# A change to a kernel

A Trainium2 kernel in raw Bass. Each change is traced through the code before it is run; then its result is given, and at the end why.

## The inputs

From the reference program:

~~~python
D_MODEL = 1024
BATCH = 1
SEQ = 1024
DEPTH = 2
D_MIX = D_MODEL
DN_HEADS = 4
DN_DK = 128
DN_DV = 128
DN_CONV = 4
DN_CHUNK = 64
DN_WIDTH = DN_HEADS * DN_DV
DN_KEY_WIDTH = DN_HEADS * DN_DK
GLA_HEADS = 4
GLA_DK = 64
GLA_DV = 128
GLA_GATE_RANK = 16
GLA_TAU = 16.0
GLA_CHUNK = 16
GLA_WIDTH = GLA_HEADS * GLA_DV
GLA_KEY_WIDTH = GLA_HEADS * GLA_DK
IN_SIZES = (DN_KEY_WIDTH, DN_KEY_WIDTH, DN_WIDTH,
            DN_WIDTH,
            DN_HEADS, DN_HEADS,
            GLA_KEY_WIDTH, GLA_KEY_WIDTH, GLA_WIDTH,
            GLA_WIDTH,
            GLA_GATE_RANK)
D_IN_PROJ = 3 * 512 + 512 + 4 + 4 + 256 + 256 + 512 + 512 + 16
DEEPNORM_ALPHA = (2.0 * DEPTH) ** 0.25
DEEPNORM_BETA = (8.0 * DEPTH) ** -0.25
NORM_EPS = 1e-6
GRID_W = 64
N_HEADS = 16
HEAD_DIM = D_MODEL // N_HEADS
NA_ROWS = 8
NA_COLS = 16
NA_QCOLS = NA_COLS
NA_KCOLS = 2 * NA_COLS
GQA_KV_HEADS = 4
GQA_GROUP = N_HEADS // GQA_KV_HEADS
Q_BLOCK = 128
ROPE_THETA = 10000.0
N_GROUPS = 4
TOP_K = 2
def setup_inputs(seed=0):
    out = dict(first_inputs(seed))
    for name, value in second_inputs(seed + 1).items():
        if name != "x":
            out[name + "_2"] = value
    return out
def setup_inputs(seed=0):
    import zlib
    import numpy as np
    out = dict(_drawn_inputs(seed))
    spreads = {}
    factors = {'gla_gate_b': 3.873,
     'dn_norm_g': 7.421,
     'gla_norm_g': 6.919,
     'ada_b_2': 4.082,
     'na_rpb_2': 8.0,
     'gqa_q_norm_2': 33.707,
     'gqa_k_norm_2': 28.215,
     'moe_b_group_2': 8.0,
     'moe_b_expert_2': 6.409}
    for name, (base, spread) in spreads.items():
        noise = np.random.default_rng([zlib.crc32(name.encode()), seed]).standard_normal(out[name].shape)
        drawn = base * np.exp(spread * noise) if base else spread * noise
        out[name] = __import__('jax').numpy.asarray(drawn.astype(out[name].dtype))
    for name, factor in factors.items():
        out[name] = (out[name] * factor).astype(out[name].dtype)
    return out
~~~

## The kernel

This version passes the check below. Parts that the changes do not touch are left out, as marked.

~~~python
import itertools
import numpy as np
import concourse.bass as bass
from concourse import mybir
F32 = mybir.dt.float32
I32 = mybir.dt.int32
ALU = mybir.AluOpType
ACT = mybir.ActivationFunctionType
AX = mybir.AxisListType
P = 128
SEQ = 1024
D = 1024
NT = SEQ // P
NK = D // P
HALF = 512
DEPTH = 2
ALPHA = (2.0 * DEPTH) ** 0.25
# ... lines 18 to 22 left out
C_GQ = C_A + DN_HEADS
C_GK = C_GQ + GLA_HEADS * GLA_DK
C_GV = C_GK + GLA_HEADS * GLA_DK
C_GZ = C_GV + GLA_HEADS * GLA_DV
# ... lines 27 to 65 left out
class Steps:
    def __init__(self, engine, semaphore):
        self.engine, self.semaphore, self.count = engine, semaphore, 0
    def settle(self, instruction):
        self.count += 1
        instruction.then_inc(self.semaphore, 1)
        self.engine.wait_ge(self.semaphore, self.count)
def make_memory(nc):
# ... lines 74 to 76 left out
    m.sem = {name: nc.alloc_semaphore(name) for name in SEMAPHORES}
# ... lines 78 to 80 left out
    m.pool_dma = [{name: nc.alloc_semaphore(f"{name}_{l}") for name in
# ... lines 82 to 84 left out
    m.ps = nc.alloc_psum_tensor("ps", [P, 8, HALF], F32)
    m.const = sb("const", [P, K_WIDTH])
    m.x_tok = sb("x_tok", [P, NT, D])
    m.xT = sb("xT", [P, NK, SEQ])
    m.mixT = sb("mixT", [P, NK, SEQ])
    m.work = sb("work", [P, 20 * SEQ])
    return m
def ident(m, n=P):
    return m.const[0:n, K_IDENT:K_IDENT + n]
def ones(m, rows=P):
    return m.const[0:rows, K_ONES:K_ONES + P]
def banks(m, b, rows=P):
    return m.ps[0:rows, b:b + 2, :].rearrange("p b n -> p (b n)")
def chunks(ap):
    return ap.rearrange("p (c n) -> p c n", n=P)
# ... lines 100 to 103 left out
def load_inputs_stage(nc, m, x, constants, c):
    loaded_a, loaded_b, loaded_c = m.sem["loaded_a"], m.sem["loaded_b"], m.sem["loaded_c"]
# ... lines 106 to 131 left out
    m.cols, m.cols2 = sb("cols", [P, 64]), sb("cols2", [P, 64])
    m.stats, m.moments = sb("stats", [P, 2, 2, 6]), sb("moments", [P, NT, 2])
    m.mods = nc.dram_tensor("scratch_mods", [DEPTH, 6 * D], F32, kind="Internal").ap()
    m.gates, m.dest = sb("gates", [P, NT, TOP_K]), sb("dest", [P, TOP_K, NT], I32)
# ... lines 136 to 140 left out
    m.spare = sb("spare", [P, 3 * HALF + 2 * HD + 512])
    m.turned, m.rope_gain = m.spare[:, 0:3 * HALF], m.spare[:, 3 * HALF:]
# ... lines 143 to 181 left out
def halves(ap):
    return [ap[:, half * HALF:(half + 1) * HALF] for half in range(2)]
# ... lines 184 to 192 left out
def hybrid_buffers(m):
    b = Places()
    unit = [m.work[:, n * SEQ:(n + 1) * SEQ] for n in range(20)]
# ... lines 196 to 231 left out
def hybrid_stage(nc, m, l, a):
# ... lines 233 to 236 left out
    columns_turned, out_loaded, columns_ready = s["signal_11"], s["signal_12"], s["signal_13"]
# ... lines 238 to 240 left out
    convolved, silued, squared, rooted, normed = (s[f"signal_{n}"] for n in range(20, 25))
# ... lines 242 to 273 left out
    with nc.Block() as block:
        @block.sync
        def _(sp):
            def load_weight(i, column):
                load_columns(sp, b.w[i], a["w_in"][l], column, P, w_loaded[i])
            def load_rows(h):
                sp.dma_start(b.G_row, g_dram[h, :].partition_broadcast(P)).then_inc(G_loaded, 16)
                sp.dma_start(b.beta_row, g_dram[4 + h, :].partition_broadcast(P)).then_inc(beta_loaded, 16)
# ... lines 282 to 321 left out
            for job, kind in enumerate(JOBS[1:], 1):
# ... lines 323 to 333 left out
                else:
                    pair = job - DN_HEADS
                    columns = (C_GK + pair * P, C_GQ + pair * P, C_GZ + pair * 2 * P, C_GZ + pair * 2 * P + P,
# ... lines 337 to 698 left out
        def _(act):
# ... lines 700 to 702 left out
            def evict(job, name, dst):
                src, free = wait_filled(act, job, name)
                act.copy(dst, src).then_inc(free, 1)
            def delta_prologue(j):
# ... lines 707 to 731 left out
                for n, (name, r) in enumerate((("sum_k", b.root_k), ("sum_q", b.root_q))):
                    for half in range(2):
                        src, free = wait_filled(act, j, f"{name}{half}")
# ... lines 735 to 746 left out
            def gated_prologue(j):
# ... lines 748 to 757 left out
                for half in range(2):
                    src, free = wait_filled(act, j, f"q{half}")
# ... lines 760 to 894 left out
        def _(pool):
            st = Steps(pool, s["pool_step"])
# ... lines 897 to 947 left out
        def _(dve):
            st = Steps(dve, s["dve_step"])
# ... lines 950 to 960 left out
            def delta_prologue(j):
# ... lines 962 to 978 left out
                for half in range(2):
                    src, free = wait_filled(dve, j, f"kk{half}")
# ... lines 981 to 984 left out
                for half in range(2):
                    cols = slice(4 * half, 4 * half + 4)
                    src, free = wait_filled(dve, j, f"v_tok{half}")
# ... lines 988 to 990 left out
                for half in range(2):
                    cols = slice(4 * half, 4 * half + 4)
                    src, free = wait_filled(dve, j, f"k_tok{half}")
# ... lines 994 to 997 left out
                for half in range(2):
                    src, free = wait_filled(dve, j, f"qk{half}")
                    dve.tensor_tensor(halves(b.attnT[par])[half], src, halves(b.decay)[half], ALU.mult).then_inc(free, 1)
                    yield f"qk{half}"
            def gated_prologue(j):
                g = j - DN_HEADS
                for half in range(2):
                    src, free = wait_filled(dve, j, f"gate{half}")
# ... lines 1006 to 1033 left out
            def modulate(j, slot):
# ... lines 1035 to 1159 left out
            st.settle(dve.tensor_tensor(b.g_rows, b.g_rows, b.pos_a, ALU.add))
            st.settle(dve.tensor_scalar(b.g_rows, b.g_rows, m.a_log[32:36, :], -1.0, ALU.mult, ALU.mult))
# ... lines 1162 to 1164 left out
            st.settle(dve.tensor_copy(m.conv[:], m.ps[:, 2, 0:52]))
# ... lines 1166 to 1169 left out
            st.settle(dve.tensor_copy(m.G_col[:], m.ps[:, 3, 0:32].rearrange("p (c h) -> p h c", h=4)))
            dve.sem_inc(columns_ready, 1)
            dve.wait_ge(c_ready, 1)
            st.settle(dve.tensor_tensor(b.c_bg, b.c_bg, m.beta_col[:], ALU.mult))
            for _ in first:
                pass
            for j, kind in enumerate(JOBS):
                (delta_body if kind == DELTA else gated_body)(j, prologue(j + 1))
            mix(len(JOBS) - 1)
    end_stage(nc, m)
def load_rows(sp, rows, semaphore):
    for dst, src in rows:
        sp.dma_start(dst, src.partition_broadcast(P)).then_inc(semaphore, 16)
def load_out_weights(sp, m, w_out, semaphore):
# ... lines 1184 to 1217 stand in the diff
                                            src[:, (4 * half + k) * P:(4 * half + k + 1) * P], ident(m))
                    last.then_inc(turned, 1)
            for n, t in enumerate(order):
                if n >= 3:
                    pe.wait_ge(y_taken, n - 2)
                first = 0 if t == 0 else begun if t in part_of else 0
                for half in range(2):
                    for k in range(begun if t < BEGUN_TILES else 0, NK):
                        last = pe.matmul(m.ps[:, 2 * (n % 3) + half, :], m.mixT[:, k, t * P:(t + 1) * P],
                                         m.xT[:, k, half * HALF:(half + 1) * HALF],
                                         start=(k == first), stop=(k == NK - 1))
                last.then_inc(y_ready, 1)
                if n >= 2:
                    turn(n - 2)
            turn(NT - 2)
            turn(NT - 1)
        @block.scalar
# ... lines 1235 to 1244 stand in the diff
                act.wait_ge(var_ready, n + 1)
                act.activation(root, m.moments[:, t, 1:2], ACT.Ln, bias=eps[:]).then_inc(ln_ready, 1)
                act.wait_ge(ln_ready, n + 1)
                act.activation(root, root, ACT.Exp, scale=-0.5).then_inc(root_ready, 1)
                if n >= 2:
                    copy_out(n - 2)
                if x_store is not None:
                    act.wait_ge(x_done, n + 1)
                    act.dma_start(x_store[t * P:(t + 1) * P, :], m.x_tok[:, t, :]).then_inc(x_stored, 16)
            copy_out(NT - 2)
            copy_out(NT - 1)
            if x_store is not None:
                act.wait_ge(x_stored, 16 * NT)
# ... lines 1258 to 1263 stand in the diff
                dve.wait_ge(gate_ready, 1)
            for n, t in enumerate(order):
                x = m.x_tok[:, t, :]
                y_t = banks(m, 2 * (n % 3))
                if t in part_of:
                    dve.scalar_tensor_tensor(x, x, ALPHA, part_of[t], ALU.mult, ALU.add).then_inc(part_added, 1)
                dve.wait_ge(y_ready, n + 1)
                if gate is not None:
                    dve.tensor_tensor(y[n % 2], y_t, gate_row, ALU.mult).then_inc(y_gated, 1)
                    dve.wait_ge(y_gated, n + 1)
                    y_t = y[n % 2]
                if t in part_of:
                    dve.wait_ge(part_added, t)
                    dve.tensor_tensor(x, x, y_t, ALU.add).then_inc(y_taken, 1)
                else:
                    dve.scalar_tensor_tensor(x, x, ALPHA, y_t, ALU.mult, ALU.add).then_inc(y_taken, 1)
                dve.wait_ge(y_taken, n + 1)
                for half in range(2):
                    last = dve.bn_stats(m.stats[:, n % 2, half, :], x[:, half * HALF:(half + 1) * HALF])
                last.then_inc(stats_ready, 1)
                dve.wait_ge(stats_ready, n + 1)
# ... lines 1285 to 1304 stand in the diff
GRID = 64
NA_RHO = 14
def relative_bias(sp, m, a):
    s = m.sem
# ... lines 1309 to 1311 left out
    sp.dma_start(rows[:, :, 48:48 + 31], table).then_inc(s["loaded_c"], 16)
    sp.wait_ge(s["loaded_c"], 16)
    with sp.Fori(0, GRID) as i:
# ... lines 1315 to 1318 left out
def clear_overflow(sp, m):
# ... lines 1320 to 1324 left out
    sp.wait_ge(s["stored"], 16 * OVERFLOW)
NA_STEPS = NT * (D // P)
# ... lines 1327 to 1329 left out
def neighbourhood_stage(nc, m, a):
    s = m.sem
    loaded = s["loaded_a"], s["loaded_b"], s["loaded_c"]
# ... lines 1333 to 1355 left out
    with nc.Block() as block:
# ... lines 1357 to 1381 left out
        def _(pe):
# ... lines 1383 to 1445 left out
            def weigh(i):
                pair, t = divmod(i, NT)
                first, rows = neighbourhood_window(t)
                blocks = (rows + 1) // 2
                pe.wait_ge(copied_a, i + 1)
                pe.wait_ge(copied_b, i + 1)
                if t == 0:
                    pe.wait_ge(evicted, PIECES * (pair + 1))
                if i:
                    pe.wait_ge(finished, i)
                v_tok = v[pair % 2].rearrange("p (t n) -> p t n", t=NT)
                for b in range(blocks):
                    for head in range(2):
                        d = slice(64 * head, 64 * head + 64)
                        last = pe.matmul(m.ps[d, 5, 2 * P:3 * P], v_tok[:, first // 2 + b, d],
                                         probT[:, head, b * P:(b + 1) * P], start=(b == 0), stop=(b == blocks - 1))
                last.then_inc(weighed, 1)
# ... lines 1463 to 1476 left out
        def _(act):
            def evict(piece):
# ... lines 1479 to 1481 left out
                src = m.ps[:, 6 + j % 2, :]
# ... lines 1483 to 1606 left out
    for (dst, col, n), semaphore in zip(((slice(0, 4 * HD), g * 4 * HD, 4 * HD),
                                         (slice(4 * HD, 5 * HD), g * HD + D, HD),
                                         (slice(5 * HD, 6 * HD), g * HD + (D + KV_HEADS * HD), HD)), semaphores):
        load_columns(sp, w[:, :, dst], weights, col, n, semaphore)
def grouped_query_stage(nc, m, a):
    s = m.sem
    loaded, tables = s["loaded_a"], s["loaded_b"]
    (projected, evicted, squared, summed, rooted, roped, scored, found, exponent, inverted, normalised, turned_4,
     turned_5, copied_4, copied_5, weighed, finished) = (s[f"signal_{n}"] for n in range(17))
    scaled, v_ready = s["signal_17"], s["signal_18"]
# ... lines 1617 to 1628 left out
    with nc.Block() as block:
# ... lines 1630 to 1641 left out
        def _(pe):
# ... lines 1643 to 1690 left out
            def weigh(i):
                g = i // 16
                pe.wait_ge(copied_4, 2 * i + 2)
                pe.wait_ge(copied_5, 2 * i + 2)
                pe.wait_ge(v_ready, 2 * (g + 1))
                if i:
                    pe.wait_ge(finished, i)
                for b in range(NT):
                    for head in range(2):
                        last = pe.matmul(m.ps[64 * head:64 * head + 64, 6, 0:P], v[g % 2][:, b, :],
                                         probT[i % 2][head][b // 4][:, b % 4 * P:(b % 4 + 1) * P], start=(b == 0), stop=(b == NT - 1))
                last.then_inc(weighed, 1)
# ... lines 1703 to 1805 left out
        def _(pool):
            st = Steps(pool, s["pool_step"])
# ... lines 1808 to 1812 left out
        def _(dve):
# ... lines 1814 to 1840 left out
            st = Steps(dve, s["dve_step"])
# ... lines 1842 to 1868 left out
N_GROUPS, PER_GROUP, N_EXPERTS, D_EXPERT, TOP_K = 4, 8, 32, 512, 2
OVERFLOW = SEQ * TOP_K // P
N_BLOCKS = N_EXPERTS + OVERFLOW
ID_SHIFT = 64
ROUND_TO_P = 1.5 * 2.0 ** 23 * P
def out_route_stage(nc, m, l, a, ln_g, ln_b, gate, modulate, x_affine=None):
    s = m.sem
# ... lines 1876 to 1881 stand in the diff
        n = int(np.prod(shape))
        view = m.work[:, at[0]:at[0] + n]
        at[0] += n
        assert at[0] <= (12 if at is early else 5) * SEQ
        return view.rearrange("p (a b) -> p a b", b=shape[1]) if len(shape) == 2 else view
    w, bias, tokens_i, tokens, e_iota = (take(early, NK, NL), take(early, NL), take(early, NT).bitcast(I32), take(early, NT),
# ... lines 1888 to 1893 left out
    pairs = TOP_K * NT
# ... lines 1895 to 1897 left out
    blocks = take(late, pairs, N_BLOCKS)
    compare, ids = take(late, OVERFLOW, N_EXPERTS), take(late, OVERFLOW)
    places = m.work[:, 5 * SEQ:5 * SEQ + pairs * P].rearrange("p (a b) -> p a b", b=P)
    iota = m.const[:, K_IOTA:K_IOTA + P]
# ... lines 1902 to 1909 stand in the diff
        @block.sync
        def _(sp):
            if x_affine is not None:
# ... lines 1913 to 1918 stand in the diff
            load_rows(sp, [(bias[:, 0:N_GROUPS], a["moe_b_group_2"][l]), (bias[:, N_GROUPS:NL], a["moe_b_expert_2"][l])],
                      bias_loaded)
            for dst, src in ((experts.gate[0], a["moe_w_gate_2"]), (experts.up[0], a["moe_w_up_2"])):
                sp.dma_start(dst, src[l, 0].rearrange("(k p) n -> p k n", p=P)).then_inc(expert_loaded, 16)
            for t in range(NT):
                if t == NT - 1:
                    sp.wait_ge(y_ready, NT)
                    sp.dma_start(experts.down[0], a["moe_w_down_2"][l, 0].rearrange("(k p) n -> p k n", p=P)).then_inc(
                        expert_loaded, 16)
                sp.wait_ge(h_done, t + 1)
                sp.dma_start(m.h_dram[t * P:(t + 1) * P, :], h[t % 2]).then_inc(h_stored, 16)
                sp.wait_ge(h_stored, 16 * (t + 1))
            sp.wait_ge(expert_loaded, 48)
# ... lines 1932 to 1944 stand in the diff
                    pe.wait_ge(w_loaded, 32)
                pe.wait_ge(copied, 2 * t + 2)
                for k in range(NK):
                    last = pe.matmul(m.ps[:, 4, t * NL:(t + 1) * NL], m.mixT[:, k, t * P:(t + 1) * P], w[:, k, :],
                                     start=(k == 0), stop=(k == NK - 1))
                last.then_inc(logits_ready, 1)
            for t in range(NT):
                if t >= 2:
                    pe.wait_ge(y_taken, t - 1)
                for half in range(2):
                    for k in range(NK):
                        last = pe.matmul(m.ps[:, 2 * (t % 2) + half, :], m.mixT[:, k, t * P:(t + 1) * P],
                                         m.xT[:, k, half * HALF:(half + 1) * HALF],
                                         start=(k == 0), stop=(k == NK - 1))
                last.then_inc(y_ready, 1)
# ... lines 1960 to 1971 left out
                if i % NT == 0:
                    pe.wait_ge(placed, i // NT + 1)
                last = pe.matmul(m.ps[:, 0, 0:N_BLOCKS], places[:, i, :], blocks[:, i, :], start=(i == 0), stop=(i == pairs - 1))
            last.then_inc(slots_summed, 1)
# ... lines 1976 to 1985 stand in the diff
                act.wait_ge(var_ready, t + 1)
                act.activation(root, m.moments[:, t, 1:2], ACT.Ln, bias=m.eps5[:]).then_inc(ln_ready, 1)
                act.wait_ge(ln_ready, t + 1)
                act.activation(root, root, ACT.Exp, scale=-0.5).then_inc(root_ready, 1)
# ... lines 1990 to 1992 left out
            for n, part in enumerate((diff, e2)):
# ... lines 1994 to 1996 left out
        def _(pool):
            pool.iota(tokens_i, pattern=[[P, NT]], base=0, channel_multiplier=1).then_inc(tokens_made, 1)
            pool.wait_ge(slots_ready, 1)
            pool.wait_ge(h_stored, 16 * NT)
            pool.indirect_dma_start(experts.x[0], None, m.h_dram,
                                    bass.IndirectOffsetOnAxis(m.slots[:, 0:1], 0)).then_inc(gathered, 16)
            pool.wait_ge(gathered, 16)
        @block.vector
        def _(dve):
            st = Steps(dve, s["dve_step"])
            do = st.settle
            dve.memset(cum[:, 0, :], 0.0)
            dve.tensor_scalar(e_iota, iota[:, 0:N_EXPERTS], float(ID_SHIFT * (PER_GROUP + 1)), None, ALU.subtract)
            dve.wait_ge(tokens_made, 1)
            dve.tensor_copy(tokens, tokens_i)
            dve.wait_ge(gate_loaded, 16)
            dve.tensor_scalar(gate_row, gate_row, 1.0, None, ALU.add).then_inc(gate_ready, 1)
            dve.wait_ge(gate_ready, 1)
            if x_affine is not None:
                dve.wait_ge(x_rows_loaded, 32)
            for t in range(NT):
                x = m.x_tok[:, t, :]
                if x_affine is not None:
# ... lines 2020 to 2023 left out
                dve.wait_ge(y_ready, t + 1)
                dve.tensor_tensor(y[t % 2], banks(m, 2 * (t % 2)), gate_row, ALU.mult).then_inc(y_gated, 1)
                dve.wait_ge(y_gated, t + 1)
                dve.scalar_tensor_tensor(x, x, ALPHA, y[t % 2], ALU.mult, ALU.add).then_inc(y_taken, 1)
                dve.wait_ge(y_taken, t + 1)
                for half in range(2):
                    last = dve.bn_stats(m.stats[:, t % 2, half, :], x[:, half * HALF:(half + 1) * HALF])
                last.then_inc(stats_ready, 1)
                dve.wait_ge(stats_ready, t + 1)
# ... lines 2033 to 2046 stand in the diff
                dve.wait_ge(scaled, t + 1)
                dve.tensor_tensor(h[t % 2], h[t % 2], shift_row, ALU.add).then_inc(h_done, 1)
            def lowest(key, values, top):
                n = values.shape[2]
# ... lines 2051 to 2056 left out
            dve.wait_ge(h_done, NT)
            dve.wait_ge(logits_ready, NT)
            do(dve.tensor_tensor(logits, m.ps[:, 4, 0:NT * NL].rearrange("p (t n) -> p t n", t=NT),
                                 each_chunk(bias), ALU.add))
            do(dve.tensor_reduce(top_g, group_logits, AX.X, ALU.max))
            dve.tensor_tensor(diff, group_logits, top_g.to_broadcast([P, NT, N_GROUPS]), ALU.subtract).then_inc(exp_in, 1)
# ... lines 2063 to 2068 left out
            for c in range(TOP_K):
# ... lines 2070 to 2130 left out
    m.xT, m.mixT = m.mixT, m.xT
def expert_buffers(m, turned_place, other_place):
    here, other, work = (t.rearrange("p a n -> p (a n)") for t in (turned_place[:], other_place[:], m.work[:].unsqueeze(1)))
    k8 = lambda v: v.rearrange("p (k n) -> p k n", n=D_EXPERT)
    k4 = lambda v: v.rearrange("p (k n) -> p k n", n=D)
    unit = [work[:, n * SEQ:(n + 1) * SEQ] for n in range(20)]
# ... lines 2137 to 2143 left out
    b.gate_row, b.ln_rows = unit[8], unit[9:11]
    return b
def load_expert(sp, m, a, l, buffers, n, expert, semaphores):
    for dst, name, semaphore in zip((buffers.gate[n], buffers.up[n], buffers.down[n]), ("gate", "up", "down"), semaphores):
        sp.dma_start(dst, a[f"moe_w_{name}_2"][l, bass.ds(expert, 1)].rearrange("a (k p) n -> p (a k) n", p=P)).then_inc(
            semaphore, 16)
def expert_engines(nc, m, block, b, n_blocks, loaded, gathered):
    s = m.sem
    x_turned, x_copied, up_ready, silued, multiplied, y_ready, y_copied = (s[f"signal_{n}"] for n in range(7))
# ... lines 2153 to 2261 left out
def experts_stage(nc, m, a, l, gate, ln_rows=()):
# ... lines 2263 to 2265 left out
    x_turned, up_ready, y_ready, y_copied, tokens_ready = (s[f"signal_{n}"] for n in (0, 2, 5, 6, 7))
    gathered = (m.pool_dma[l]["gathered_a"], m.pool_dma[l]["gathered_b"])
    loads = [[s["loaded_a"], s["loaded_b"], s["loaded_d"]], [s[f"signal_{n}"] for n in (8, 9, 10)]]
    stored = s["stored"], s["prefetched"]
    with nc.Block() as block:
        @block.sync
        def _(sp):
            last = sp.value_load(m.overflow[0:1, 0:1], min_val=0, max_val=N_EXPERTS - 1)
            def load(n, part):
# ... lines 2275 to 2277 left out
                src = (w[l, n].rearrange("(k p) n -> p k n", p=P) if n < N_EXPERTS else
# ... lines 2279 to 2284 left out
            for n in range(N_FIXED):
# ... lines 2286 to 2294 left out
                sp.wait_ge(y_ready, n + 1)
# ... lines 2296 to 2304 left out
        def _(pool):
            for n in range(1, N_FIXED):
                if n >= 2:
                    pool.wait_ge(x_turned, n - 1)
                pool.indirect_dma_start(b.x[n % 2], None, m.h_dram,
                                        bass.IndirectOffsetOnAxis(m.slots[:, n:n + 1], 0)).then_inc(gathered[n % 2], 16)
        expert_engines(nc, m, block, b, N_FIXED,
                       lambda n: [(semaphore, 16 * ((n + 1) // 2)) for semaphore in loads[n % 2]] if n else None,
# ... lines 2313 to 2320 stand in the diff
                    expert = sp.value_load(m.overflow[0:1, bass.ds(o + 1, 1)], min_val=0, max_val=N_EXPERTS - 1)
                    load_expert(sp, m, a, l, b, 0, expert, loads[0])
                    sp.wait_ge(y_copied, 1)
                    sp.dma_start(y_blocks[:, bass.ds(o + N_FIXED, 1), :], b.y[0].unsqueeze(1)).then_inc(s["stored"], 16)
                    sp.wait_ge(s["stored"], 16)
                @block.gpsimd
                def _(pool):
# ... lines 2328 to 2332 left out
                    pool.sem_inc(tokens_ready, 1)
                expert_engines(nc, m, block, b, 1, lambda n: [(semaphore, 16) for semaphore in loads[0]],
                               lambda n: (tokens_ready, 1))
            end_stage(nc, m)
def combine_stage(nc, m, l, columns=None, out=None, first_weights=None):
    s = m.sem
    unit = [m.work[:, n * SEQ:(n + 1) * SEQ] for n in range(20)]
    y = [[unit[2 * n + c] for c in range(2)] for n in range(4)]
# ... lines 2341 to 2348 stand in the diff
    first_loaded = s["loaded_b"], s["loaded_c"], s["loaded_d"]
    with nc.Block() as block:
        @block.sync
        def _(sp):
            if columns is not None:
                for dst, src in zip((ln_g, ln_b, shift, scale), columns):
                    sp.dma_start(dst, src.rearrange("(k p) -> p k", p=P), allow_slow_non_contiguous=True).then_inc(
                        columns_loaded, 16)
                load_group_weights(sp, first_weights, group_buffers(m).w, 0, first_loaded)
                sp.wait_ge(columns_loaded, 64)
                for loaded in first_loaded:
                    sp.wait_ge(loaded, 16)
            if out is not None:
                for t in range(NT):
                    sp.wait_ge(x_done, t + 1)
                    sp.dma_start(out[t * P:(t + 1) * P, :], m.x_tok[:, t, :]).then_inc(out_stored, 16)
                sp.wait_ge(out_stored, 16 * NT)
        @block.gpsimd
# ... lines 2367 to 2379 stand in the diff
                pe.wait_ge(normed, t + 1)
                if t >= 2 and t % 2 == 0:
                    pe.wait_ge(copied_a, 4 * (t // 2))
                    pe.wait_ge(copied_b, 4 * (t // 2))
                for k in range(NK):
                    last = pe.transpose(m.ps[:, k // 2, k % 2 * 2 * P + t % 2 * P:k % 2 * 2 * P + (t % 2 + 1) * P],
                                        m.x_tok[:, t, k * P:(k + 1) * P], ident(m))
                last.then_inc(turned, 1)
            def begin_projection(n):
                for loaded in first_loaded:
                    pe.wait_ge(loaded, 16)
                pe.wait_ge(copied_a, 4 * (n // 2 + 1))
                pe.wait_ge(copied_b, 4 * (n // 2 + 1))
# ... lines 2393 to 2405 left out
        def _(act):
            def weigh(t):
                act.wait_ge(gathered[t % 4], 32 * (t // 4 + 1))
                act.activation(y[t % 4][0], y[t % 4][0], ACT.Copy, scale=m.gates[:, t, 0:1]).then_inc(weighted, 1)
            def copy_out(pair):
                act.wait_ge(turned, 2 * pair + 2)
                act.wait_ge(columns_ready, 1)
                for k in range(NK // 2):
                    dst, src = turned_out(k, pair)
                    act.activation(dst, src, ACT.Identity, bias=shift[:, k:k + 1],
                                   scale=scale[:, k:k + 1]).then_inc(copied_a, 1)
            def moments(t):
                act.wait_ge(x_mixed, t + 1)
                act.activation(scrap, m.x_tok[:, t, :], ACT.Copy, accum_out=x_sum[:, t:t + 1]).then_inc(x_summed, 1)
                act.wait_ge(mean_ready, t + 1)
                act.wait_ge(x_summed, t + 1)
                act.activation(scrap, m.x_tok[:, t, :], ACT.Square, bias=m.cols[:, 8 + t:9 + t],
# ... lines 2423 to 2430 stand in the diff
                    act.wait_ge(var_ready, t + 1)
                    act.activation(root, m.moments[:, t, 1:2], ACT.Ln, bias=m.eps5[:]).then_inc(ln_ready, 1)
                else:
                    moments(t)
# ... lines 2435 to 2441 stand in the diff
                    act.activation(m.x_tok[:, t, :], m.x_tok[:, t, :], ACT.Identity, bias=m.cols[:, 8 + t:9 + t],
                                   scale=root).then_inc(normed, 1)
                    if t >= 2 and t % 2 == 0:
                        copy_out(t // 2 - 1)
            if columns is not None:
                copy_out(NT // 2 - 1)
        @block.vector
        def _(dve):
# ... lines 2450 to 2463 stand in the diff
                dve.wait_ge(stats_ready, t + 1)
                dve.bn_aggr(m.moments[:, t, :], m.stats[:, t % 2, :, :]).then_inc(var_ready, 1)
                dve.wait_ge(var_ready, t + 1)
            def minus_mean(t):
                dve.wait_ge(x_summed, t + 1)
                dve.tensor_scalar(m.cols[:, 8 + t:9 + t], x_sum[:, t:t + 1], -1.0 / D, None, ALU.mult).then_inc(mean_ready, 1)
                dve.wait_ge(mean_ready, t + 1)
            def finish(t):
                x = m.x_tok[:, t, :]
                dve.wait_ge(x_squared, t + 1)
                dve.scalar_tensor_tensor(x, x, m.cols[:, 8 + t:9 + t], g_row, ALU.add, ALU.mult).then_inc(centred, 1)
                dve.wait_ge(centred, t + 1)
                dve.wait_ge(root_ready, t + 1)
                dve.scalar_tensor_tensor(x, x, m.cols[:, t:t + 1], b_row, ALU.mult, ALU.add).then_inc(x_done, 1)
            def copy_out(pair):
                dve.wait_ge(turned, 2 * pair + 2)
                for k in range(NK // 2, NK):
                    dst, src = turned_out(k, pair)
                    dve.tensor_scalar(dst, src, scale[:, k:k + 1], shift[:, k:k + 1], ALU.mult, ALU.add).then_inc(copied_b, 1)
            if columns is not None:
                dve.wait_ge(columns_loaded, 64)
                st.settle(dve.tensor_scalar(scale, scale, 1.0, None, ALU.add))
# ... lines 2486 to 2491 stand in the diff
                    mix(t + 1)
                if columns is not None:
                    dve.wait_ge(root_ready, t + 1)
                    dve.scalar_tensor_tensor(m.cols[:, 8 + t:9 + t], m.moments[:, t, 0:1], -1.0, m.cols[:, t:t + 1],
                                             ALU.mult, ALU.mult).then_inc(offset, 1)
# ... lines 2497 to 2502 left out
            if columns is None:
                finish(NT - 1)
            if columns is not None:
                dve.wait_ge(columns_ready, 1)
                copy_out(NT // 2 - 1)
    end_stage(nc, m)
def program(nc, a, out):
# ... lines 2510 to 2513 left out
    mods = [[m.mods[l, n * D:(n + 1) * D] for n in range(6)] for l in range(DEPTH)]
# ... lines 2515 to 2553 left out
~~~

## The check

Each version is built for the chip and then run in the instruction-level simulator with its race detector on. The run must end, and the outputs must be finite and agree with the reference within bounds. A version can fail by a data race, a semaphore race, a deadlock, NaN or inf, wrong values, a read of memory that it has not written, or a refusal by the build. The simulator fills memory that was never written with NaN and refuses most reads of bytes that still belong to an earlier tile.

## Change 1, to the kernel above

~~~diff
--- before.py
+++ after.py
@@ -1184,34 +1184,51 @@
     for k in range(0, NK, 2):
         sp.dma_start(m.xT[:, k:k + 2, :], w_out[k * P:(k + 2) * P, :].rearrange("(k p) n -> p k n", p=P)).then_inc(
             semaphore, 16)
+def load_affine(sp, m, ln_g, ln_b, modulate, semaphore):
+    sources = [ln_g, ln_b] + ([modulate[1], modulate[0]] if modulate is not None else [])
+    for n, src in enumerate(sources):
+        sp.dma_start(m.cols2[:, 8 * n:8 * n + 8], src.rearrange("(k p) -> p k", p=P), allow_slow_non_contiguous=True).then_inc(
+            semaphore, 16)
+def affine_columns(m, modulate):
+    columns = [m.cols2[:, 8 * n:8 * n + 8] for n in range(4)]
+    return (columns[2], columns[3]) if modulate is not None else (columns[0], columns[1])
+def join_affine(dve, st, m, modulate, loaded, ready):
+    gain, offset, scale, shift = [m.cols2[:, 8 * n:8 * n + 8] for n in range(4)]
+    dve.wait_ge(loaded, 64 if modulate is not None else 32)
+    if modulate is not None:
+        st.settle(dve.tensor_scalar(scale, scale, 1.0, None, ALU.add))
+        st.settle(dve.tensor_tensor(offset, offset, scale, ALU.mult))
+        dve.tensor_tensor(shift, shift, offset, ALU.add)
+        st.settle(dve.tensor_tensor(scale, scale, gain, ALU.mult))
+    dve.sem_inc(ready, 1)
 def out_stage(nc, m, ln_g, ln_b, eps, gate=None, modulate=None, x_store=None, background=None, begun=0):
     s = m.sem
     unit = [m.work[:, n * SEQ:(n + 1) * SEQ] for n in range(20)]
-    g_row, b_row, gate_row, scale_row, shift_row = unit[0:5]
-    y, h = unit[5:7], unit[7:10]
-    (y_ready, y_gated, y_taken, stats_ready, var_ready, ln_ready, root_ready, centred, x_done, scaled, h_done, turned,
+    g_row, b_row, gate_row = unit[0:3]
+    y, normed = unit[5:7], unit[7:10]
+    scale, shift = affine_columns(m, modulate)
+    (y_ready, y_gated, y_taken, stats_ready, var_ready, ln_ready, root_ready, norm_done, x_done, scaled, joined, turned,
      copied, h_stored, x_stored, gate_ready) = (s[f"signal_{n}"] for n in range(16))
     order = (0, 4, 1, 5, 2, 6, 3, 7) if begun else range(NT)
     part_of = begun_places(m) if begun else {}
     part_added = s["signal_16"]
-    rows_loaded, gate_loaded, shift_loaded = s["loaded_a"], s["loaded_b"], s["loaded_c"]
+    rows_loaded, gate_loaded, columns_loaded = s["loaded_a"], s["loaded_b"], s["signal_17"]
     with nc.Block() as block:
         @block.sync
         def _(sp):
             if gate is not None:
                 load_rows(sp, [(gate_row, gate)], gate_loaded)
             load_rows(sp, [(g_row, ln_g), (b_row, ln_b)], rows_loaded)
-            if modulate is not None:
-                load_rows(sp, [(scale_row, modulate[1]), (shift_row, modulate[0])], shift_loaded)
+            load_affine(sp, m, ln_g, ln_b, modulate, columns_loaded)
             if background is not None:
                 background(sp)
         @block.tensor
         def _(pe):
             def turn(n):
-                pe.wait_ge(h_done if modulate is not None else x_done, n + 1)
+                pe.wait_ge(norm_done, n + 1)
                 if n:
                     pe.wait_ge(copied, 2 * n)
-                src = h[n % 3] if modulate is not None else m.x_tok[:, order[n], :]
+                src = normed[n % 3]
                 for half in range(2):
                     for k in range(4):
                         last = pe.transpose(m.ps[:, 6 + half, k * P:(k + 1) * P],
@@ -1235,10 +1252,13 @@
         def _(act):
             def copy_out(n):
                 t = order[n]
+                act.wait_ge(joined, 1)
                 for half in range(2):
                     act.wait_ge(turned, 2 * n + half + 1)
-                    act.copy(m.mixT[:, 4 * half:4 * half + 4, t * P:(t + 1) * P],
-                             chunks(m.ps[:, 6 + half, :])).then_inc(copied, 1)
+                    for k in range(4 * half, 4 * half + 4):
+                        last = act.activation(m.mixT[:, k, t * P:(t + 1) * P], m.ps[:, 6 + half, k % 4 * P:(k % 4 + 1) * P],
+                                              ACT.Identity, bias=shift[:, k:k + 1], scale=scale[:, k:k + 1])
+                    last.then_inc(copied, 1)
             act.preload_act_table_set("natural_log_exp_and_others")
             for n, t in enumerate(order):
                 root = m.cols[:, t:t + 1]
@@ -1258,6 +1278,7 @@
         @block.vector
         def _(dve):
             dve.memset(unit[14], 0.0).then_inc(s["dve_done"], 1)
+            st = Steps(dve, s["dve_step"])
             if gate is not None:
                 dve.wait_ge(gate_loaded, 16)
                 dve.tensor_scalar(gate_row, gate_row, 1.0, None, ALU.add).then_inc(gate_ready, 1)
@@ -1285,20 +1306,17 @@
                 dve.bn_aggr(m.moments[:, t, :], m.stats[:, n % 2, :, :]).then_inc(var_ready, 1)
                 dve.wait_ge(var_ready, n + 1)
                 if n == 0:
+                    join_affine(dve, st, m, modulate, columns_loaded, joined)
                     dve.wait_ge(rows_loaded, 32)
-                dve.scalar_tensor_tensor(x, x, m.moments[:, t, 0:1], g_row, ALU.subtract, ALU.mult).then_inc(centred, 1)
-                dve.wait_ge(centred, n + 1)
+                if n >= 3:
+                    dve.wait_ge(turned, 2 * (n - 2))
                 dve.wait_ge(root_ready, n + 1)
-                dve.scalar_tensor_tensor(x, x, m.cols[:, t:t + 1], b_row, ALU.mult, ALU.add).then_inc(x_done, 1)
-                if modulate is not None:
-                    if n == 0:
-                        dve.wait_ge(shift_loaded, 32)
-                    if n >= 3:
-                        dve.wait_ge(turned, 2 * (n - 2))
-                    dve.wait_ge(x_done, n + 1)
-                    dve.scalar_tensor_tensor(h[n % 3], scale_row, 1.0, x, ALU.add, ALU.mult).then_inc(scaled, 1)
-                    dve.wait_ge(scaled, n + 1)
-                    dve.tensor_tensor(h[n % 3], h[n % 3], shift_row, ALU.add).then_inc(h_done, 1)
+                dve.tensor_scalar(normed[n % 3], x, m.moments[:, t, 0:1], m.cols[:, t:t + 1], ALU.subtract, ALU.mult).then_inc(
+                    norm_done, 1)
+                dve.wait_ge(norm_done, n + 1)
+                dve.tensor_tensor(x, normed[n % 3], g_row, ALU.mult).then_inc(scaled, 1)
+                dve.wait_ge(scaled, n + 1)
+                dve.tensor_tensor(x, x, b_row, ALU.add).then_inc(x_done, 1)
     end_stage(nc, m)
     m.xT, m.mixT = m.mixT, m.xT
 HD = 64
@@ -1876,6 +1894,8 @@
     unit = [m.work[:, n * SEQ:(n + 1) * SEQ] for n in range(20)]
     g_row, b_row, gate_row, scale_row, shift_row = unit[0:5]
     y, h, x_g_row, x_b_row = unit[5:7], unit[7:9], unit[9], unit[10]
+    normed = m.spare[:, 0:D], m.spare[:, D:2 * D]
+    scale, shift = affine_columns(m, modulate)
     NL = N_GROUPS + N_EXPERTS
     early, late = [11 * SEQ], [0]
     def take(at, *shape):
@@ -1902,8 +1922,9 @@
     experts = expert_buffers(m, m.mixT, m.xT)
     (y_ready, y_gated, y_taken, stats_ready, var_ready, ln_ready, root_ready, centred, x_done, scaled, h_done, turned,
      copied, h_stored, gate_ready, x_scaled, x_ready, logits_ready, hot_ready, ranked, exp_in, exp_out, placed, slots_summed,
-     slots_ready, tokens_made) = (s[f"signal_{n}"] for n in range(26))
+     slots_ready, tokens_made, norm_done, joined) = (s[f"signal_{n}"] for n in range(28))
     rows_loaded, gate_loaded, shift_loaded, x_rows_loaded = s["loaded_a"], s["loaded_b"], s["loaded_c"], s["loaded_d"]
+    columns_loaded = s["signal_28"]
     w_loaded, bias_loaded, expert_loaded = s["loaded_e"], s["prefetched"], s["stored"]
     gathered = m.pool_dma[l]["gathered_a"]
     with nc.Block() as block:
@@ -1913,6 +1934,7 @@
                 load_rows(sp, [(x_g_row, x_affine[0]), (x_b_row, x_affine[1])], x_rows_loaded)
             load_rows(sp, [(gate_row, gate)], gate_loaded)
             load_rows(sp, [(g_row, ln_g), (b_row, ln_b)], rows_loaded)
+            load_affine(sp, m, ln_g, ln_b, modulate, columns_loaded)
             load_rows(sp, [(scale_row, modulate[1]), (shift_row, modulate[0])], shift_loaded)
             sp.dma_start(w[:, :, 0:N_GROUPS], a["moe_w_group_2"][l].rearrange("(k p) n -> p k n", p=P)).then_inc(w_loaded, 16)
             sp.dma_start(w[:, :, N_GROUPS:NL], a["moe_w_expert_2"][l].rearrange("(k p) n -> p k n", p=P)).then_inc(w_loaded, 16)
@@ -1932,13 +1954,13 @@
         @block.tensor
         def _(pe):
             def turn(t):
-                pe.wait_ge(h_done, t + 1)
+                pe.wait_ge(norm_done, t + 1)
                 if t:
                     pe.wait_ge(copied, 2 * t)
                 for half in range(2):
                     for k in range(4):
                         last = pe.transpose(m.ps[:, 6 + half, k * P:(k + 1) * P],
-                                            h[t % 2][:, (4 * half + k) * P:(4 * half + k + 1) * P], ident(m))
+                                            normed[t % 2][:, (4 * half + k) * P:(4 * half + k + 1) * P], ident(m))
                     last.then_inc(turned, 1)
             def route(t):
                 if t == 0:
@@ -1976,10 +1998,13 @@
         @block.scalar
         def _(act):
             def copy_out(t):
+                act.wait_ge(joined, 1)
                 for half in range(2):
                     act.wait_ge(turned, 2 * t + half + 1)
-                    act.copy(m.mixT[:, 4 * half:4 * half + 4, t * P:(t + 1) * P],
-                             chunks(m.ps[:, 6 + half, :])).then_inc(copied, 1)
+                    for k in range(4 * half, 4 * half + 4):
+                        last = act.activation(m.mixT[:, k, t * P:(t + 1) * P], m.ps[:, 6 + half, k % 4 * P:(k % 4 + 1) * P],
+                                              ACT.Identity, bias=shift[:, k:k + 1], scale=scale[:, k:k + 1])
+                    last.then_inc(copied, 1)
             act.preload_act_table_set("natural_log_exp_and_others")
             for t in range(NT):
                 root = m.cols[:, t:t + 1]
@@ -2033,14 +2058,19 @@
                 dve.bn_aggr(m.moments[:, t, :], m.stats[:, t % 2, :, :]).then_inc(var_ready, 1)
                 dve.wait_ge(var_ready, t + 1)
                 if t == 0:
+                    join_affine(dve, st, m, modulate, columns_loaded, joined)
                     dve.wait_ge(rows_loaded, 32)
                     dve.wait_ge(shift_loaded, 32)
-                dve.scalar_tensor_tensor(x, x, m.moments[:, t, 0:1], g_row, ALU.subtract, ALU.mult).then_inc(centred, 1)
-                dve.wait_ge(centred, t + 1)
-                dve.wait_ge(root_ready, t + 1)
-                dve.scalar_tensor_tensor(x, x, m.cols[:, t:t + 1], b_row, ALU.mult, ALU.add).then_inc(x_done, 1)
                 if t >= 2:
                     dve.wait_ge(turned, 2 * (t - 1))
+                dve.wait_ge(root_ready, t + 1)
+                dve.tensor_scalar(normed[t % 2], x, m.moments[:, t, 0:1], m.cols[:, t:t + 1], ALU.subtract, ALU.mult).then_inc(
+                    norm_done, 1)
+                dve.wait_ge(norm_done, t + 1)
+                dve.tensor_tensor(x, normed[t % 2], g_row, ALU.mult).then_inc(centred, 1)
+                dve.wait_ge(centred, t + 1)
+                dve.tensor_tensor(x, x, b_row, ALU.add).then_inc(x_done, 1)
+                if t >= 2:
                     dve.wait_ge(h_stored, 16 * (t - 1))
                 dve.wait_ge(x_done, t + 1)
                 dve.scalar_tensor_tensor(h[t % 2], scale_row, 1.0, x, ALU.add, ALU.mult).then_inc(scaled, 1)
@@ -2313,8 +2343,8 @@
                        lambda n: (gathered[n % 2], 16 * (n // 2 + 1)))
     end_stage(nc, m)
     overflow_blocks = nc.values_load(m.overflow[0:1, OVERFLOW:OVERFLOW + 1], min_val=0, max_val=OVERFLOW)
-    with nc.Fori(0, OVERFLOW - 1) as o:
-        with nc.If(overflow_blocks > o + 1):
+    with nc.If(overflow_blocks > 1):
+        with nc.Fori(0, OVERFLOW - 1) as o:
             with nc.Block() as block:
                 @block.sync
                 def _(sp):
@@ -2341,8 +2371,10 @@
     g_row, b_row = expert_buffers(m, m.xT, m.mixT).ln_rows
     ln_g, ln_b, shift, scale = [m.cols2[:, 8 * n:8 * n + 8] for n in range(4)]
     (weighted, summed, x_mixed, stats_ready, var_ready, ln_ready, root_ready, offset, normed, centred, x_done,
-     turned, copied_a, copied_b, columns_ready, out_stored, x_summed, mean_ready, x_squared) = (
-        s[f"signal_{n}"] for n in range(19))
+     turned, copied_a, copied_b, columns_ready, out_stored, x_summed, mean_ready, x_squared, gates_spread) = (
+        s[f"signal_{n}"] for n in range(20))
+    spread_gate = [[m.work[:, 12 * SEQ + (2 * t + c) * P:12 * SEQ + (2 * t + c + 1) * P] for c in range(TOP_K)]
+                   for t in range(NT)]
     x_sum, square_sum, scrap = m.cols[:, 16:24], m.cols[:, 24:32], unit[11]
     columns_loaded = s["loaded_a"]
     gathered = [m.pool_dma[l][name] for name in ("combined_a", "combined_b", "combined_c", "combined_d")]
@@ -2367,13 +2399,23 @@
         def _(pool):
             for t in range(NT):
                 if t >= 4:
-                    pool.wait_ge(x_mixed, t - 3)
+                    pool.wait_ge(x_mixed if columns is not None else summed, t - 3)
                 for c in range(TOP_K):
                     pool.indirect_dma_start(y[t % 4][c], None, m.y_dram, bass.IndirectOffsetOnAxis(
                         m.dest[:, c, t:t + 1], 0)).then_inc(gathered[t % 4], 16)
         @block.tensor
         def _(pe):
             if columns is None:
+                for t in range(NT):
+                    pe.wait_ge(gates_spread, 2 * t + 2)
+                    pe.wait_ge(gathered[t % 4], 32 * (t // 4 + 1))
+                    if t >= 4:
+                        pe.wait_ge(x_mixed, t - 3)
+                    for half in range(2):
+                        for c in range(TOP_K):
+                            last = pe.matmul(m.ps[:, 2 * (t % 4) + half, :], spread_gate[t][c], halves(y[t % 4][c])[half],
+                                             start=(c == 0), stop=(c == TOP_K - 1))
+                    last.then_inc(summed, 1)
                 return
             w = group_buffers(m).w
             def turn(t):
@@ -2423,8 +2465,9 @@
                                accum_out=square_sum[:, t:t + 1]).then_inc(x_squared, 1)
                 act.wait_ge(x_squared, t + 1)
             act.preload_act_table_set("natural_log_exp_and_others")
-            weigh(0)
-            weigh(1)
+            if columns is not None:
+                weigh(0)
+                weigh(1)
             for t in range(NT):
                 root = m.cols[:, t:t + 1]
                 if columns is not None:
@@ -2435,7 +2478,7 @@
                     act.activation(root, square_sum[:, t:t + 1], ACT.Ln, bias=m.eps5[:], scale=1.0 / D).then_inc(ln_ready, 1)
                 act.wait_ge(ln_ready, t + 1)
                 act.activation(root, root, ACT.Exp, scale=-0.5).then_inc(root_ready, 1)
-                if t + 2 < NT:
+                if columns is not None and t + 2 < NT:
                     weigh(t + 2)
                 if columns is not None:
                     act.wait_ge(offset, t + 1)
@@ -2450,14 +2493,16 @@
             st = Steps(dve, s["dve_step"])
             def mix(t):
                 x = m.x_tok[:, t, :]
+                if columns is None:
+                    dve.wait_ge(summed, t + 1)
+                    dve.scalar_tensor_tensor(x, x, ALPHA, banks(m, 2 * (t % 4)), ALU.mult, ALU.add).then_inc(x_mixed, 1)
+                    return
                 dve.wait_ge(weighted, t + 1)
                 dve.scalar_tensor_tensor(y[t % 4][1], y[t % 4][1], m.gates[:, t, 1:2], y[t % 4][0],
                                          ALU.mult, ALU.add).then_inc(summed, 1)
                 dve.wait_ge(summed, t + 1)
                 dve.scalar_tensor_tensor(x, x, ALPHA, y[t % 4][1], ALU.mult, ALU.add).then_inc(x_mixed, 1)
                 dve.wait_ge(x_mixed, t + 1)
-                if columns is None:
-                    return
                 for half in range(2):
                     last = dve.bn_stats(m.stats[:, t % 2, half, :], x[:, half * HALF:(half + 1) * HALF])
                 last.then_inc(stats_ready, 1)
@@ -2486,6 +2531,11 @@
                 st.settle(dve.tensor_tensor(ln_b, ln_b, scale, ALU.mult))
                 dve.tensor_tensor(scale, scale, ln_g, ALU.mult)
                 dve.tensor_tensor(shift, shift, ln_b, ALU.add).then_inc(columns_ready, 1)
+            else:
+                for t in range(NT):
+                    for c in range(TOP_K):
+                        dve.tensor_scalar(spread_gate[t][c], ident(m), m.gates[:, t, c:c + 1], None, ALU.mult).then_inc(
+                            gates_spread, 1)
             mix(0)
             for t in range(NT):
                 if t + 1 < NT:
~~~

### Trace

1. Hunks in order.
- `load_affine`, `affine_columns`, `join_affine` are new: `m.cols2[:, 0:32]`, four 8-wide columns, DMA increments, one `sem_inc`.
- `out_stage`: scale/shift rows go; `normed` takes units 7 to 9; `norm_done`, `joined`; `columns_loaded` is `signal_17`; `turn` reads `normed`.
- `out_stage` ACT: four Identity activations per half replace one copy, banks 6 and 7.
- `out_stage` DVE: `Steps` added; normalise, multiply, add.
- `out_route_stage`: `normed` in `m.spare[:, 0:2048]`, signals 26 to 28, same ACT and DVE change; `h` remains for the DRAM store.
- Overflow: `If` moves outside `Fori`.
- `combine_stage`, `columns is None`: `spread_gate` at work columns 12288 to 14335; PE sums in all eight banks; `weigh` skipped; `mix` returns early.

2. Column algebra. Sources are `[ln_g, ln_b]` plus `modulate[1], modulate[0]`, which land as gain, offset, scale, shift. The join gives scale+1, offset·(scale+1), shift+offset, scale·gain. The old path was (1+s)(n·g+b)+sh = n·g(1+s)+b(1+s)+sh. These agree. Without modulation the returned pair is `columns[0], columns[1]`, gain and offset, with a wait of 32 for two DMAs; with it, 64 for four. The layout `(k p) -> p k` matches `mixT[:, k, ...]` and `bias=shift[:, k:k+1]`.

3. Is the shift add complete when `dve.sem_inc(ready, 1)` fires? It has no increment of its own. The next DVE instruction, scale·gain, is settled: `then_inc` plus `wait_ge`. The Trainium skill, in its PSUM page, calls the VectorE queue strict FIFO, and its VectorE page says the next op starts after the pipe drains. The settled later op therefore covers the add. The add reads `offset` only after that was settled, and scale·gain reads a settled `scale`. A sequencer increment is a poor completion signal by itself, but here it follows a completed wait. Closed.

4. `out_stage` by hand, n = 0. DVE waits `var_ready` 1, joins, waits rows 32, waits `root_ready` 1, writes `normed[0]`, increments `norm_done` to 1. It waits for that before writing x from `normed[0]*g_row`, waits `scaled` 1, then adds `b_row` in place. The read of x precedes its overwrite by a wait.
n = 3: `turned >= 2` means turn(0) has read `normed[0]`. PE issues turn(0) at its n = 2, needing only `norm_done` 1. n = 7: `turned >= 10` is turn(4), issued by PE at its n = 6, needing `norm_done` 5 and `copied` 8. ACT reaches copy_out(3), giving 8, at its n = 5. ACT at n waits `x_done` n+1 only when storing, and DVE supplies it from `root_ready` n+1, incremented earlier by ACT. No cycle.

5. Does ACT wait too early on `joined`? copy_out(0) occurs at ACT n = 2; `joined` rises at DVE n = 0, whose needs are the column DMAs and `var_ready`. No return edge from copy_out(0). Bank 6 is read after `turned` 2n+1 while PE writes bank 7; PE rewrites either only after `copied` 2n. `last.then_inc(copied, 1)` covers the three earlier activations by ACT's FIFO order. Identity is a filler function; the combine stage's ACT work already uses it under the same preloaded set.

6. Is the last `x_done` increment left unobserved when `x_store` is None? PE now waits on `norm_done`. `end_stage` is unprinted, but the old code left `copied` 15 and 16 unobserved too, since turn(7) waits only for 14, and those writes feed the next stage. The same stage end must settle ACT's tail; that this holds for DVE's tail is likely and not printed.

7. `out_route_stage`. `m.spare` is 1536+128+512 = 2176 columns; `normed` needs 2048, so it fits. It overlaps `m.turned` (0 to 1535) and `m.rope_gain` (from 1536). Is either live across this stage? The lines that fill and read them are left out; nothing printed in this stage or in the expert stages reads them. This stays open as a risk of overwritten values.
t = 2: `turned >= 2` is turn(0), the reader of `normed[0]`. `h[0]` is rewritten after `h_stored >= 16`, the wait kept as `16 * (t - 1)`; PE no longer reads `h`, so dropping the `turned` guard from it loses nothing. The exact place of `turn` in PE's loop is left out, but turn now depends on the earlier `norm_done` and the DVE wait on `turned` has the same value as before; what now lies behind it at trip t, `norm_done` and `x_done` t+1, is not needed by turn(t-2). ACT's root for trip t itself waits for `var_ready` t+1, already given, and `joined`, which ACT's earlier copy_out waits for, is given at t = 0. `st` exists before `join_affine` is called.
Signals 26 to 28 need entries in `SEMAPHORES`, left out.

8. Overflow. With more than one overflow block, o runs 0 to 14: overflow index at most 15, y block at most 14+33 = 47 of 48. Are unused entries legal? `last = sp.value_load(m.overflow[0:1, 0:1], ..., max_val=N_EXPERTS - 1)` and the fixed gather of slot column 32 already run with possibly no overflow, so an empty block's id and slots must be in range there; `slots_summed` covers all 48 columns. Extra blocks write y rows that no destination names. Each trip still has its own Block and `end_stage`.

9. Combine, last layer. `spread_gate[t][c]` is identity times the gate per partition, a diagonal, so `lhsT.T @ y` is gate·y per row. Its 16 tiles of 128 columns fill units 12 and 13; y is units 0 to 7, ln rows 9 and 10, scrap 11: disjoint. DVE gives `gates_spread` 16 in all; PE at t waits 2t+2, ending at 16.
t = 0: PE waits `gathered[0] >= 32`, writes banks 0 and 1, `summed` 1; DVE adds into x, `x_mixed` 1. t = 4: the pool waits `summed >= 1`, so y[0] has been read; PE waits `x_mixed >= 1`, so banks 0 and 1 have been read, and `gathered[0] >= 64`. t = 7: `x_mixed >= 4`, banks 6 and 7. PE and DVE never share a bank unordered. Each matmul is 512 fp32 columns, one bank, with start on c = 0 and stop on c = 1. DVE takes one PSUM operand.

10. Does the early return in `mix` lose an order? The removed DVE wait on `x_mixed` was for the later reads of x. Those are in `finish(t)`, which waits `x_squared` t+1; ACT reaches that only after `x_mixed` t+1. `minus_mean` reads only `x_sum` after `x_summed`. Two reads of x by ACT also follow `x_mixed`. ACT's skipped `weigh` leaves `weighted` without a waiter in this mode, since the only wait on it follows the early return. No hang.

11. Weighing. No certain fault follows. The riskiest new access is `normed` in `m.spare`, whose size closes and whose other users are unseen; in the combine, the bank reuse closes with `pe.wait_ge(x_mixed, t - 3)`. The forecast is a pass, with overwritten gain values or a missing semaphore name as the remaining doubts.

Verdict before the run: it passes the check (chance of passing: 77 in 100).

### Result

The version passed the check. It also gave the right result on a Trainium2 chip.

## Why change 1 passed

A near version failed with a semaphore race:

~~~text
SemaphoreRace: SP (I-5015) waits for semaphore $102 loaded_c >= 16, which can be met by SP (I-5009) (incremented it to 16) and also by SP (I-5012) (incremented it to 48): on hardware the wait may pass after either.
~~~

From that version to this one:

~~~diff
--- before.py
+++ after.py
@@ -1213,5 +1213,5 @@
     part_of = begun_places(m) if begun else {}
     part_added = s["signal_16"]
-    rows_loaded, gate_loaded, columns_loaded = s["loaded_a"], s["loaded_b"], s["loaded_c"]
+    rows_loaded, gate_loaded, columns_loaded = s["loaded_a"], s["loaded_b"], s["signal_17"]
     with nc.Block() as block:
         @block.sync
~~~

The change makes `out_stage` load its affine columns on every call; before, `loaded_c` was `shift_loaded`, fed only under `if modulate is not None`. Right after `load_affine`, the same SP queue runs `background(sp)`. One printed SP helper, `relative_bias`, issues a DMA with `then_inc(s["loaded_c"], 16)` and then does `sp.wait_ge(s["loaded_c"], 16)`.

With `columns_loaded` on `loaded_c`, two column DMAs would raise it to 16 and 32 and the table DMA to 48. The message fits: `I-5015` waits for 16, `I-5009` gives 16 and `I-5012` gives 48. Likely `I-5009` is the first column load and `I-5012` the table load; the message names neither, and the call that passes the background is not printed. The wait could then pass before the table has landed.

The line that prevents this is `s["loaded_a"], s["loaded_b"], s["signal_17"]`. It gives the columns a semaphore that no other printed line of this stage uses: the tuple takes signals 0 to 15 and `part_added` takes 16.

The rule, one wait that increments of different DMAs, not ordered with each other, can each meet, is the message's. The DMA page agrees: only the full count proves a landing, and two DMAs in flight should not share a semaphore on which a wait asks for less than their total.

The trace in hindsight. The forecast was right, but no step tested the deciding risk. Step 1 notes that `columns_loaded` is `signal_17`, and step 2 counts 64 and 32; neither asks what `background(sp)` waits on. Steps 4, 5, 9 and 10 soundly close reuse of `normed`, the banks and x.

Step 3's "the next op starts after the pipe drains" is too strong: the VectorE page says an op that is not held starts earlier. The settled multiply after the shift add likely still covers it, by the strict FIFO queue that step 3 also cites; the page's remark that one intervening op removes a stale read was measured between VectorE ops, not for a ScalarE reader.

Step 8 rested on the unprinted `N_FIXED` (its 33) and on unseen slots and ids of empty blocks; step 7 on the unseen users of `m.spare` and on `SEMAPHORES`; step 6 on `end_stage`. The pass and the correct chip result show no harm from these in the runs made.

To carry over. When a stage starts loading something unconditionally on a semaphore, check every callback that runs on that queue in the same block, here `background(sp)`, for a wait on the same semaphore with a count that the new increments can meet.
